# A change to a kernel

A Trainium2 kernel in raw Bass. Each change is traced through the code before it is run; then its result is given, and at the end why.

## The inputs

From the reference program:

~~~python
D_MODEL = 1024
BATCH = 1
SEQ = 256
DEPTH = 2
HEAD_DIM = 64
D_MIX = D_MODEL
SSM_WIDTH = D_MIX // 4
SSM_CH = 16
SSM_GROUPS = SSM_WIDTH // SSM_CH
SSM_STATE = 64
ATTN_HEADS = (D_MIX - SSM_WIDTH) // (2 * HEAD_DIM)
MLA_HEADS = ATTN_HEADS
MLA_NOPE = HEAD_DIM
MLA_ROPE = HEAD_DIM // 2
MLA_V = HEAD_DIM
MLA_Q_RANK = 192
MLA_KV_RANK = 128
NSA_HEADS = ATTN_HEADS
NSA_KV_HEADS = 2
NSA_REP = NSA_HEADS // NSA_KV_HEADS
NSA_DIM = HEAD_DIM
CMP_BLOCK = 32
CMP_STRIDE = 16
SEL_BLOCK = 64
SEL_TOPN = 8
WINDOW = 256
REL_BUCKETS = 32
REL_MAX_DIST = 128
XATTN_HEADS = 4
XATTN_DIM = D_MODEL // XATTN_HEADS
MEM_TOKENS = 256
FF_DENSE = 2816
N_EXPERTS = 8
TOP_K = 2
FF_EXPERT = 3584
Q_BLOCK = 128
ROPE_THETA = 10000.0
EPS = 1e-6
NEG_INF = -1e30
FORCE = 1e9
N_DENSE = (DEPTH + 1) // 2
N_MOE = DEPTH // 2
MLA_WIDTH = MLA_HEADS * MLA_V
NSA_WIDTH = NSA_HEADS * NSA_DIM
IN_COLS = sum(IN_SPLITS)
kernel_name = "hymba_s5_mla_nsa_moe_trunk"
~~~

The reference program's inputs, by name, type and shape:

~~~text
x: float32 [1, 256, 1024]
mem: float32 [1, 256, 1024]
w_in: float32 [2, 1024, 1778]
w_out: float32 [2, 1024, 1024]
mix_norm: float32 [2, 1024]
out_norm: float32 [2, 1024]
ssm_a_re: float32 [2, 16, 64]
ssm_a_im: float32 [2, 16, 64]
ssm_b_re: float32 [2, 16, 64, 16]
ssm_b_im: float32 [2, 16, 64, 16]
ssm_c_re: float32 [2, 16, 16, 64]
ssm_c_im: float32 [2, 16, 16, 64]
ssm_d: float32 [2, 256]
ssm_log_dt: float32 [2, 16]
ssm_w_glu: float32 [2, 256, 256]
mla_q_norm: float32 [2, 192]
mla_w_uq: float32 [2, 192, 576]
mla_kv_norm: float32 [2, 128]
mla_w_ukv: float32 [2, 128, 768]
nsa_cmp_pe: float32 [2, 2, 32, 64]
nsa_cmp_w1: float32 [2, 2, 2048, 64]
nsa_cmp_w2: float32 [2, 2, 64, 64]
rel_bias: float32 [32, 6]
xattn_norm: float32 [2, 1024]
mem_norm: float32 [2, 1024]
xattn_wq: float32 [2, 1024, 1024]
xattn_wkv: float32 [2, 1024, 2048]
xattn_wo: float32 [2, 1024, 1024]
ffn_norm: float32 [2, 1024]
dense_w_gate: float32 [1, 1024, 2816]
dense_w_up: float32 [1, 1024, 2816]
dense_w_down: float32 [1, 2816, 1024]
moe_router: float32 [1, 1024, 8]
moe_w_gate: float32 [1, 8, 1024, 3584]
moe_w_up: float32 [1, 8, 1024, 3584]
moe_w_down: float32 [1, 8, 3584, 1024]
final_norm: float32 [1024]
~~~

## The kernel

This version passes the check below. Parts that the changes do not touch are left out, as marked.

~~~python
import math
from contextlib import ExitStack
import concourse.bass as bass
from concourse import mybir
import numpy as np
ALU = mybir.AluOpType
ACT = mybir.ActivationFunctionType
AX = mybir.AxisListType
F32 = mybir.dt.float32
F32R = mybir.dt.float32r
U32 = mybir.dt.uint32
I32 = mybir.dt.int32
P = 128
D = 1024
KD = D // P
T = 256
TT = T // P
L = 2
NH = 6
HD = 64
# ... lines 21 to 26 left out
FD, FE = 2816, 3584
NE = 8
PIECE = 256
DENSE_PIECES, MOE_PIECES = FD // PIECE, FE // PIECE
EPS = 1e-6
NEG = -1e30
BUCKETS, MAX_DIST = 32, 128
RING = 6
SLOT = 2048
COMMON = 27
DENSE_CHUNKS = 3 * DENSE_PIECES
MOE_CHUNKS = 3 * MOE_PIECES
# ... lines 39 to 48 left out
LPW = _at
C_MIX, C_OUT, C_XN, C_MEM, C_FFN = 0, 8, 16, 24, 32
C_ARE, C_AIM, C_LDT, C_D, C_KVN, C_QN, C_PE = 40, 48, 56, 64, 66, 67, 69
assert C_PE + 2 * NPAIR == LP["cols"][1]
# ... lines 53 to 59 stand in the diff
ROT = 5
JOBS = []
def _job(name, eng, chunk=None):
    JOBS.append((name, eng, chunk))
# ... lines 64 to 114 left out
    _job(f"xw{_i}_1", "dve", 24 + 2 * _i)
for _i in range(4):
    _job(f"fT{_i}", "act")
NAMES = [j[0] for j in JOBS]
# ... lines 119 to 125 stand in the diff
            place[name] = (nc.sbuf_base + 31) // 32 * 32
            return ctx.enter_context(nc.sbuf_tensor(name, shape, dt))
        def over(name, shape, of, at=0):
            return nc.alloc_sbuf_tensor_at(name, shape, F32R, offset=place[of] + 4 * at)
        def sem(name):
            return ctx.enter_context(nc.semaphore(name))
# ... lines 132 to 134 left out
        row = sb("row", [P, TT, D])
        col = sb("col", [P, KD, T])
        memraw = sb("memraw", [P, KD, T])
        btab = sb("btab", [P, NH, T])
        cst = sb("cst", [P, CSW])
        lp = sb("lp", [P, LPW])
# ... lines 141 to 154 left out
        xk = sb("xk", [P, KD, T])
# ... lines 156 to 161 left out
        hid = sb("hid", [HD, 2, 32])
        hidr = sb("hidr", [HD, 96])
        vbd = sb("vbd", [96, 384])
        xc = sb("xc", [P, TT, NH, 16])
        pc = sb("pc", [P, TT, NH, 16])
        eight = sb("eight", [P, 16])
        upper = over("upper", [P, 3, SLOT], "attn")
# ... lines 169 to 181 stand in the diff
            return cst[:, a:a + w]
        def lpv(name):
            a, w = LP[name]
            return lp[:, a:a + w]
        ident = cs("ident")
# ... lines 187 to 189 left out
        half = cs("half")
        cols = lpv("cols")
# ... lines 192 to 204 left out
        bigf = big[:, :, :, :].rearrange("p a b n -> p (a b n)")
# ... lines 206 to 230 left out
        banks = [ctx.enter_context(nc.psum_tensor(f"bank{i}", [P, 512], F32)) for i in range(8)]
# ... lines 232 to 297 left out
        route_pe = lsem("route_pe")
        flag_ready = lsem("flag_ready")
        clear_range = range(min(s.num for s in per_layer), max(s.num for s in per_layer) + 1)
        assert len(clear_range) == len(per_layer)
# ... lines 302 to 314 stand in the diff
            return NAMES.index(name)
        def bank(name):
            return banks[index(name) % ROT]
        def wait_free(eng, name):
# ... lines 319 to 321 left out
            old, by, _ = JOBS[n]
            eng.wait_ge(act_drained if by == "act" else dve_drained, DRAINS[by].index(old) + 1)
        def wait_tile(eng, l, name):
            c = JOBS[index(name)][2]
            if c is None:
                eng.wait_ge(mm_done, PLAIN.index(name) + 1)
            else:
                eng.wait_ge(weights_used, l * LAYER_CHUNKS + RING + c + 1)
        def wait_drained(eng, name):
            by = JOBS[index(name)][1]
            eng.wait_ge(act_drained if by == "act" else dve_drained, DRAINS[by].index(name) + 1)
        def kv_group(i):
            return (i % NH) // 3
        def f32(ap):
            return ap.bitcast(F32)
        def split_product(pe, to, x_up, x_lo, w_up, w_lo, start, stop):
            pe.matmul(to, x_up, w_up, start=start, stop=False, skip_group_check=True)
            pe.matmul(to, x_up, w_lo, start=False, stop=False, skip_group_check=True)
            return pe.matmul(to, x_lo, w_up, start=False, stop=stop, skip_group_check=True)
        def layer_chunk_upper(act, l, c):
            act.wait_ge(landed[c % RING], 16 * (LAYER_CHUNKS // RING * l + c // RING + 1))
# ... lines 343 to 360 left out
        def dense_pe(pe):
            f0 = COMMON
            def part(i, half, n):
# ... lines 364 to 366 left out
                up, lo = upper[:, q % 3, :], lower[:, q % RING, :]
                for t in range(TT):
                    if half == 0 and n is not None:
                        pe.wait_ge(hid_done, TT * (n - 1) + t + 1)
                    for k in range(4):
                        x = slice(t * P, (t + 1) * P)
                        kk = 4 * half + k
# ... lines 374 to 379 left out
            def turn(i, n):
                pe.wait_ge(hid_done, TT * n + TT)
                for f in range(2):
                    for t in range(TT):
                        c = f * T + t * P
                        ins = pe.transpose(banks[2][:, c:c + P], hr[:, i % 2, t, f * P:(f + 1) * P], ident)
                ins.then_inc(hT_tr, 1)
            def down(i, n, start=False, last=False):
                q = f0 + (3 * i + 2 if last else 3 * i + 4)
                pe.wait_ge(split_done, 3 * n + (3 if last else 5))
                pe.wait_ge(hT_done, n + 1)
                up, lo = upper[:, q % 3, :], lower[:, q % RING, :]
                for f in range(2):
                    for t in range(TT):
                        x = slice(f * T + t * P, f * T + (t + 1) * P)
                        for nn in range(2):
                            w = slice(f * 1024 + nn * 512, f * 1024 + (nn + 1) * 512)
                            ins = split_product(pe, banks[3 + 2 * t + nn][:, :], htu[:, i % 2, x], htl[:, i % 2, x],
                                                up[:, w], lo[:, w], start and f == 0, last and f == 1)
                ins.then_inc(weights_used, 1)
            def step(i, n, start=False):
                part(i + 1, 0, n + 1)
                turn(i, n)
                part(i + 1, 1, n + 1)
                down(i, n, start)
# ... lines 405 to 415 left out
            pe.wait_ge(weights_used, RING + LAYER_CHUNKS)
        lg = bigf[:, 3072:3088].rearrange("p (t e) -> p t e", t=TT)
        sel = bigf[:, 3088:3104].rearrange("p (t e) -> p t e", t=TT)
        comb = bigf[:, 3104:3120].rearrange("p (t e) -> p t e", t=TT)
        rank = bigf[:, 3120:3136].rearrange("p (t e) -> p t e", t=TT)
        oh1 = bigf[:, 3136:3152].rearrange("p (t e) -> p t e", t=TT)
        cnt = bigf[:, 3152:3160]
        idf = bigf[:, 3160:3168]
        wd = bigf[:, 3168:3176]
        router = cs("router")
        iota8 = cs("iota8")
        before = cs("before")
        ones = cs("ones")
        def route_on_pe(pe):
# ... lines 430 to 434 left out
            pe.wait_ge(route, 1)
            pe.matmul(banks[6][:, 0:8], before, sel[:, 0, :], start=True, stop=True)
            pe.matmul(banks[6][:, 8:16], before, sel[:, 1, :], start=True, stop=False)
            pe.matmul(banks[6][:, 8:16], ones, sel[:, 0, :], start=False, stop=True)
# ... lines 439 to 444 stand in the diff
        N = MOE_PIECES
        def moe_pe(pe, m, used, first):
# ... lines 447 to 531 stand in the diff
                upper_part(act, landed, COMMON, c, r, weights_used, RING + COMMON if first else RING + COMMON + c - 2 + 6 * r,
                           upper_done)
            def silu(i, n):
                for t in range(TT):
                    if t == 0:
                        act.wait_ge(gu_done, n + 1)
                    else:
                        act.wait_ge(weights_used, RING + COMMON + (2 if isinstance(n, int) and n == 0 else 3 * n + 1))
                    if not (isinstance(n, int) and n == 0):
                        act.wait_ge(hid_done, TT * (n - 1) + t + 1)
                    act.activation(gs[:, i % 2, t, :], banks[t][:, 0:256], ACT.Silu).then_inc(silu_done, 1)
            def copy_units(i, n):
                act.wait_ge(hT_tr, n + 1)
                if not (isinstance(n, int) and n < 2):
                    act.wait_ge(weights_used, RING + COMMON + 3 * n - 1)
                act.activation(htu[:, i % 2, :], banks[2][:, :], ACT.Copy).then_inc(units_upper, 1)
            def step(i, n, r=0, chunks=3):
                copy_units(i, n)
                up(3 * i + 5, r)
                silu(i + 1, n + 1)
                for c in range(1, chunks):
                    up(3 * i + 5 + c, r)
# ... lines 554 to 566 left out
            step(DENSE_PIECES - 2, DENSE_PIECES - 2, chunks=1)
            copy_units(DENSE_PIECES - 1, DENSE_PIECES - 1)
        def moe_act(act, m, used, base, land, first, features):
            def up(c, e, r=0):
# ... lines 571 to 640 stand in the diff
            def product(i, n):
                for t in range(TT):
                    dve.wait_ge(silu_done, TT * n + t + 1)
                    if t == 0 and not (isinstance(n, int) and n < 2):
                        dve.wait_ge(hT_tr, n - 1)
                    dve.tensor_tensor(hr[:, i % 2, t, :], gs[:, i % 2, t, :], banks[t][:, 256:512], ALU.mult).then_inc(hid_done, 1)
            def units(i, n):
                dve.wait_ge(units_upper, n + 1)
                dve.tensor_tensor(htl[:, i % 2, :], banks[2][:, :], f32(htu[:, i % 2, :]), ALU.subtract).then_inc(hT_done, 1)
            def step(i, n, r=0, chunks=3):
                units(i, n)
                low(3 * i + 5, 6 * r)
                product(i + 1, n + 1)
                for c in range(1, chunks):
                    low(3 * i + 5 + c, 6 * r)
            low(0)
            low(1)
            for k in range(4):
# ... lines 659 to 662 left out
                dve.tensor_tensor(w, x, f32(u), ALU.subtract).then_inc(col_split, 1)
# ... lines 664 to 676 left out
            for t in range(TT):
                for n in range(2):
                    hs = h[:, t, n * 512:(n + 1) * 512]
                    dve.tensor_tensor(hs, hs, banks[3 + 2 * t + n][:, :], ALU.add).then_inc(ffn_added, 1)
        def route_on_dve(dve):
            n = [0]
            def link(ins):
                n[0] += 1
                ins.then_inc(ar1, 1)
                dve.wait_ge(ar1, n[0])
# ... lines 687 to 708 left out
            dve.tensor_scalar(flag[0:1, 0:1], eight[0:1, 10:11], float(P) + 0.5, None, ALU.is_gt).then_inc(flag_ready, 1)
# ... lines 710 to 714 left out
            link(dve.tensor_tensor(wd[:, 0:2], wd[:, 0:2], wd[:, 2:4], ALU.mult))
            for t in range(TT):
                link(dve.tensor_scalar(comb[:, t, :], comb[:, t, :], wd[:, t:t + 1], None, ALU.mult))
# ... lines 718 to 800 stand in the diff
            sp.dma_start(row[:, :, :], mem.rearrange("(t p) n -> p t n", p=P)).then_inc(mem_landed, 16)
            sp.dma_start(cst[:, :], consts).then_inc(cst_landed, 16)
            sp.dma_start(bigf[0:33, 0:512], onehot).then_inc(bias_landed, 16)
            sp.dma_start(bigf[0:33, 512:518], relb).then_inc(bias_landed, 16)
            sp.dma_start(h[:, :, :], x.rearrange("(t p) n -> p t n", p=P)).then_inc(x_landed, 16)
            ncols = LP["cols"][1]
            sp.dma_start(lp[:, 0:ncols], lparams[0][:, 0:ncols]).then_inc(cols_landed, 16)
            def stream(first, count, used, land):
                rounds, rest = divmod(count, RING)
                for s in range(RING):
                    sp.wait_ge(used, s + 1)
                    sp.dma_start(ring[:, s, :], weights[first + s]).then_inc(land[s], 16)
                if land is landed:
                    sp.dma_start(lp[:, ncols:], lparams[0][:, ncols:]).then_inc(lp_landed, 16)
                    sp.wait_ge(p_dve, 4 + NH)
                    sp.dma_start(scratch[:, :, :].rearrange("h p n -> p h n"),
                                 bigf[:, 1408:1408 + NH * 384].rearrange("p (h n) -> p h n", h=NH)).then_inc(s_scr, 16)
# ... lines 818 to 820 left out
                with sp.Fori(1, rounds) as r:
                    for s in range(RING):
                        sp.wait_ge(used, r * RING + (s + 1))
                        sp.dma_start(ring[:, s, :], weights[first + r * RING + s]).then_inc(land[s], 16)
                for s in range(rest):
                    sp.wait_ge(used, rounds * RING + s + 1)
                    sp.dma_start(ring[:, s, :], weights[first + rounds * RING + s]).then_inc(land[s], 16)
# ... lines 828 to 838 left out
        def _(pe):
# ... lines 840 to 880 left out
            def split_features_out(name, c):
                up, lo = split_chunk(c)
# ... lines 883 to 889 left out
            def split_tokens_out(stage, c0, x_up, x_lo):
                for part in range(2):
                    up, lo = split_chunk(c0 + part)
                    for t in range(TT):
# ... lines 894 to 896 left out
                        for k in range(4):
                            x, w, kk = slice(t * P, (t + 1) * P), slice(k * 512, (k + 1) * 512), 4 * part + k
# ... lines 899 to 905 left out
            pe.sem_inc(moe[1]["used"], RING)
# ... lines 907 to 1172 left out
            def link(ins):
                seq[0] += 1
                ins.then_inc(act_seq, 1)
                act.wait_ge(act_seq, seq[0])
# ... lines 1177 to 1346 left out
        def _(dve):
            seq = [0]
            def link(ins):
                seq[0] += 1
                ins.then_inc(dve_seq, 1)
                dve.wait_ge(dve_seq, seq[0])
# ... lines 1353 to 1388 left out
            with dve.Fori(0, L) as l:
# ... lines 1390 to 1394 left out
                dt_, x1, th, kk, red, ab, mag, sn, cn, abr, abi, den, nr, fr, fi, tmp = q
# ... lines 1396 to 1479 left out
                wait_tile(dve, l, "hid")
# ... lines 1481 to 1552 left out
                def group_outputs(n):
# ... lines 1554 to 1560 left out
                    for t in range(TT):
# ... lines 1562 to 1564 left out
                        to = row[:, t, a:a + 384]
# ... lines 1566 to 1601 left out
                def transposes_lower(stage, gain, n):
                    for i in range(4):
                        dve.wait_ge(tr_upper, n + i + 1)
                        for k in range(2):
                            kk = 2 * i + k
# ... lines 1607 to 1610 left out
                def add_to_h(stage, chunks):
                    for n in range(2):
                        for c in chunks[n]:
                            layer_chunk_lower(dve, c)
                        for t in range(TT):
                            wait_tile(dve, l, f"{stage}{n}_{t}")
                            hs = h[:, t, n * 512:(n + 1) * 512]
# ... lines 1618 to 1668 left out
            dve.sem_inc(flag_again, 1)
# ... lines 1670 to 1672 left out
            with dve.Else():
                dve.nop()
            for t in range(TT):
                squares(h[:, t, :], bigf[:, t * D:(t + 1) * D], ss[:, t:t + 1]).then_inc(f_dve, 1)
# ... lines 1677 to 1683 stand in the diff
        @block.gpsimd
        def _(pool):
            seq = [0]
            def link(ins):
                seq[0] += 1
                ins.then_inc(pool_seq, 1)
                pool.wait_ge(pool_seq, seq[0])
            def tt(out, a, b, op):
                return pool.tensor_tensor(out, a, b, op)
            def power(a, n, counter):
                tt(rstd[:, a:a + n], ss[:, a:a + n], half[:, 0:1].broadcast_to([P, n]), ALU.pow).then_inc(counter, 1)
# ... lines 1695 to 1697 left out
            with pool.Fori(0, L) as l:
# ... lines 1699 to 1723 left out
                pool.sem_inc(pool_note, 1)
# ... lines 1725 to 1727 left out
                for j in range(8):
# ... lines 1729 to 1735 left out
                    pool.sem_inc(state_ready, 1)
# ... lines 1737 to 1739 left out
                power(0, 2, rstd_ready)
                pool.wait_ge(ss_ready, 5)
                power(0, 2, rstd_ready)
# ... lines 1743 to 1756 stand in the diff
def constants():
    c = np.zeros((P, CSW), np.float32)
    def put(name, a):
        at, w = CS[name]
        c[:a.shape[0], at:at + w] = a
# ... lines 1762 to 1773 left out
    put("ones", np.ones((P, P), np.float32))
    put("iota", np.broadcast_to(np.arange(256, dtype=np.float32), (P, 256)))
    put("iota8", np.broadcast_to(np.arange(8, dtype=np.float32), (P, 8)))
# ... lines 1777 to 1782 stand in the diff
    nf = np.maximum(n, exact).astype(np.float32)
    large = exact + (np.log(nf / np.float32(exact)) / np.float32(math.log(MAX_DIST / exact)) * np.float32(BUCKETS - exact)).astype(np.int32)
    bucket = np.where(n < exact, n, np.minimum(large, BUCKETS - 1))
# ... lines 1786 to 1788 left out
def blocks(w):
    return w.reshape(-1, P, w.shape[-1]).transpose(1, 0, 2)
def pack_weights(a):
    out = np.zeros((CHUNKS, P, SLOT), np.float32)
    c = 0
    def put(x):
        nonlocal c
        x = x.reshape(P, -1)
        out[c, :, :x.shape[1]] = x
        c += 1
    def put_pair(w, n):
# ... lines 1800 to 1818 stand in the diff
        def take(*ranges):
            x = np.concatenate([w[:, s:e] for s, e in ranges], axis=1)
            if x.shape[1] < 256:
# ... lines 1822 to 1838 left out
            put_pair(a["w_out"][l], n)
        for i in range(XH):
            put(blocks(a["xattn_wq"][l][:, i * 256:(i + 1) * 256]))
# ... lines 1842 to 1851 stand in the diff
    out = np.zeros((P, LPW), np.float32)
    def put(name, x, off=0):
        at, w = LP[name]
        x = x.reshape(x.shape[0], -1)
        out[:x.shape[0], at + off:at + off + x.shape[1]] = x
# ... lines 1857 to 1891 left out
def kernel(**inputs):
# ... lines 1893 to 1895 left out
    cst, onehot = constants()
    at, w = CS["router"]
    cst[:, at:at + w] = blocks(a["moe_router"][0]).reshape(P, w)
    relb = np.concatenate([a["rel_bias"], np.full((1, NH), NEG / 8, np.float32)], axis=0)
    arrays = {
        "x": np.ascontiguousarray(a["x"][0]), "mem": np.ascontiguousarray(a["mem"][0]),
        "weights": pack_weights(a), "lparams": np.stack([pack_layer(a, l) for l in range(L)]),
        "consts": cst, "onehot": onehot, "relb": relb, "fgain": a["final_norm"][None, :],
    }
    nc = bacc.Bacc("TRN2", target_bir_lowering=False, num_devices=1)
# ... lines 1906 to 1911 stand in the diff
~~~

## The check

Each version is built for the chip and then run in the instruction-level simulator with its race detector on. The run must end, and the outputs must be finite and agree with the reference within bounds. A version can fail by a data race, a semaphore race, a deadlock, NaN or inf, wrong values, a read of memory that it has not written, or a refusal by the build. The simulator fills memory that was never written with NaN and refuses most reads of bytes that still belong to an earlier tile.

## Change 1, to the kernel above

~~~diff
--- before.py
+++ after.py
@@ -53,7 +53,7 @@
 CS = {}
 _at = 0
 for _n, _w in (("ident", 128), ("cmask", 256), ("rope", 64), ("before", 128), ("ones", 128), ("iota", 256), ("iota8", 8),
-               ("okc", 2), ("vcm", 6), ("half", 4), ("router", 64)):
+               ("okc", 2), ("vcm", 6), ("half", 4), ("router", 64), ("dump", 4)):
     CS[_n] = (_at, _w)
     _at += _w
 CSW = _at
@@ -119,7 +119,7 @@
 assert len(set(NAMES)) == len(NAMES)
 DRAINS = {e: [j[0] for j in JOBS if j[1] == e] for e in ("act", "dve")}
 PLAIN = [j[0] for j in JOBS if j[2] is None]
-def trunk(nc, x, mem, weights, lparams, consts, onehot, relb, fgain, out, scratch):
+def trunk(nc, x, mem, weights, lparams, consts, onehot, relb, fgain, out, scratch, routed, expert_out):
     with ExitStack() as ctx:
         place = {}
         def sb(name, shape, dt=F32):
@@ -169,13 +169,15 @@
         lower = over("lower", [P, RING, SLOT], "ring")
         colu = over("colu", [P, KD, T], "xv")
         coll = over("coll", [P, KD, T], "xk")
-        xeu = over("xeu", [P, KD, P], "xk")
-        xel = over("xel", [P, KD, P], "g")
+        xeu = [over("xeu0", [P, KD, P], "xk"), over("xeu1", [P, KD, P], "col")]
+        xel = [over("xel0", [P, KD, P], "g"), over("xel1", [P, KD, P], "col", KD * P)]
         htu = over("htu", [P, 2, 512], "big", 1024)
         htl = over("htl", [P, 2, 512], "pt")
         colr = over("colr", [P, KD, T], "col")
         xor = over("xor", [P, KD, T], "big", KD * T)
         idx = sb("idx", [P, 8], U32)
+        to_slot = sb("to_slot", [P, 4], U32)
+        from_slot = sb("from_slot", [P, 4], U32)
         flag = sb("flag", [1, 1], I32)
         def cs(name):
             a, w = CS[name]
@@ -302,13 +304,15 @@
         moe = []
         for i in range(2):
             moe.append({n: sem(f"moe{i}_{n}") for n in (
-                "onehot", "gathered", "xe", "oh_t", "oh", "gu", "silu", "hid", "htr", "ht", "down", "y", "scat", "added", "used",
-                "upper", "split", "ht_up", "xe_up")})
+                "onehot", "gathered", "xe", "oh_t", "oh", "silu", "hid", "htr", "ht", "y", "scat", "added", "used",
+                "upper", "split", "ht_up", "xe_up", "index", "sent", "rows0", "rows1", "stored", "ye_free", "fetched",
+                "merged")})
         flag_again = sem("flag_again")
         final_ready = sem("final_ready")
         p_dve, p_act, p_pool, p_pe = sem("p_dve"), sem("p_act"), sem("p_pool"), sem("p_pe")
         f_dve, f_act, f_pool = sem("f_dve"), sem("f_act"), sem("f_pool")
         fg_landed = sem("fg_landed")
+        zeroed = sem("zeroed")
         row_free = sem("row_free")
         landed2 = [sem(f"landed_again{i}") for i in range(RING)]
         def index(name):
@@ -439,6 +443,17 @@
             pe.matmul(banks[6][:, 16:24], ones, sel[:, 0, :], start=True, stop=False)
             pe.matmul(banks[6][:, 16:24], ones, sel[:, 1, :], start=False, stop=True).then_inc(route_pe, 1)
             pe.wait_ge(route, 2)
+        xr = memraw[:, :, :].rearrange("p (b k) n -> p b (k n)", b=2)
+        fetched = lp[:, 128:128 + 4 * D].rearrange("p (j n) -> p j n", j=4)
+        fg = lp[:, 128 + 4 * D:128 + 5 * D]
+        slot8 = bigf[:, 3200:3216].rearrange("p (t e) -> p t e", t=TT)
+        over8 = bigf[:, 3216:3232].rearrange("p (t e) -> p t e", t=TT)
+        base8 = bigf[:, 3232:3240]
+        choice = bigf[:, 3264:3296].rearrange("p (t c e) -> p t c e", t=TT, c=2)
+        picked = bigf[:, 3296:3328].rearrange("p (t c e) -> p t c e", t=TT, c=2)
+        pos4 = bigf[:, 3328:3332]
+        over4 = bigf[:, 3332:3336]
+        src4 = bigf[:, 3336:3340]
         oh = xvf[:, 0:256].rearrange("p (t j) -> p t j", t=TT)
         ohT = xvf[:, 256:512]
         ye = xkf[:, 1024:2048]
@@ -447,85 +462,98 @@
             def operands(c, count):
                 pe.wait_ge(m["split"], count)
                 return upper[:, (first + c) % 3, :], lower[:, (first + c) % RING, :]
-            def part(i, half, e, n=None):
-                c = half if n is None else 3 * i - 1 + half
-                up, lo = operands(c, MOE_CHUNKS * e + (c + 1 if n is None else 3 * n + half))
-                if half == 0 and n is not None and not (isinstance(n, int) and n < 2):
-                    pe.wait_ge(m["hid"], N * e + n - 1)
+            def part(i, half, buf, count):
+                up, lo = operands(3 * i - 1 + half, count)
                 for k in range(4):
                     w = slice(k * 512, (k + 1) * 512)
                     kk = 4 * half + k
-                    ins = split_product(pe, banks[i % 2][:, :], xeu[:, kk, :], xel[:, kk, :], up[:, w], lo[:, w],
+                    ins = split_product(pe, banks[i % 2][:, :], xeu[buf][:, kk, :], xel[buf][:, kk, :], up[:, w], lo[:, w],
                                         half == 0 and k == 0, half == 1 and k == 3)
                 ins.then_inc(used, 1)
-            def turn(i, e, n):
-                pe.wait_ge(m["hid"], N * e + n + 1)
+            def turn(i, g):
+                pe.wait_ge(m["hid"], g + 1)
                 for f in range(2):
                     ins = pe.transpose(banks[2][:, f * P:(f + 1) * P], hr[:, i % 2, 0, f * P:(f + 1) * P], ident)
                 ins.then_inc(m["htr"], 1)
-            def down(i, e, n, start=False, last=False):
-                up, lo = operands(3 * i + 2 if last else 3 * i + 4, MOE_CHUNKS * e + 3 * n + (3 if last else 5))
-                pe.wait_ge(m["ht"], N * e + n + 1)
+            def down(i, g, start=False, stop=False, final=False):
+                up, lo = operands(3 * i + 2 if final else 3 * i + 4, 3 * g + (3 if final else 5))
+                pe.wait_ge(m["ht"], g + 1)
                 for f in range(2):
                     x = slice(f * P, (f + 1) * P)
                     for nn in range(2):
                         w = slice(f * 1024 + nn * 512, f * 1024 + (nn + 1) * 512)
                         ins = split_product(pe, banks[3 + nn][:, :], htu[:, i % 2, x], htl[:, i % 2, x], up[:, w], lo[:, w],
-                                            start and f == 0, last and f == 1)
+                                            start and f == 0, stop and f == 1)
                 ins.then_inc(used, 1)
-            def gather(e):
-                pe.wait_ge(m["onehot"], e + 1)
+            def gather_first():
+                pe.wait_ge(m["onehot"], 1)
                 for k in range(KD):
                     for t in range(TT):
                         ins = pe.matmul(banks[5 + k // 4][:, (k % 4) * P:(k % 4 + 1) * P], row[:, t, k * P:(k + 1) * P], oh[:, t, :],
                                         start=(t == 0), stop=(t == TT - 1))
                 ins.then_inc(m["gathered"], 1)
-            def turn_onehot(e):
-                pe.wait_ge(m["added"], 4 * e + 1)
+            def turn_rows(e, buf, loads):
+                pe.wait_ge(m[f"rows{buf}"], 16 * loads)
+                pe.wait_ge(m["xe"], e)
+                for k in range(KD):
+                    ins = pe.transpose(banks[5 + k // 4][:, (k % 4) * P:(k % 4 + 1) * P], xr[:, buf, k * P:(k + 1) * P], ident)
+                ins.then_inc(m["gathered"], 1)
+            def turn_onehot():
+                pe.wait_ge(m["onehot"], 2)
                 for t in range(TT):
                     ins = pe.transpose(banks[7][:, t * P:(t + 1) * P], oh[:, t, :], ident)
                 ins.then_inc(m["oh_t"], 1)
-            def scatter(e):
-                pe.wait_ge(m["y"], e + 1)
-                pe.wait_ge(m["oh"], e + 1)
+            def scatter_last():
+                pe.wait_ge(m["y"], NE + 1)
+                pe.wait_ge(m["oh"], 1)
                 for t in range(TT):
                     for nn in range(2):
                         q = 2 * t + nn
                         pe.matmul(banks[(5, 6, 7, 2)[q]][:, :], ohT[:, t * P:(t + 1) * P], ye[:, nn * 512:(nn + 1) * 512],
                                   start=True, stop=True).then_inc(m["scat"], 1)
-            def step(i, e, n, start=False):
-                part(i + 1, 0, e, n + 1)
-                turn(i, e, n)
-                part(i + 1, 1, e, n + 1)
-                down(i, e, n, start)
-            def pieces(e, boundary):
-                part(1, 0, e, 1)
-                turn_onehot(e)
-                turn(0, e, 0)
-                part(1, 1, e, 1)
-                down(0, e, 0, start=True)
-                step(1, e, 1)
+            def step(i, e, n, buf, after, start=False, stop=False):
+                g = N * e + n
+                part(i + 1, 0, after, 3 * g + 3)
+                turn(i, g)
+                part(i + 1, 1, after, 3 * g + 4)
+                if start:
+                    pe.wait_ge(m["y"], e + 1)
+                down(i, g, start, stop)
+            def expert(e, buf, loads=None):
+                step(0, e, 0, buf, buf, start=True)
+                step(1, e, 1, buf, buf)
                 with pe.Fori(1, N // 2 - 1) as r:
-                    step(0, e, 2 * r)
-                    step(1, e, 2 * r + 1)
-                step(N - 2, e, N - 2)
-                turn(N - 1, e, N - 1)
-                if boundary:
-                    gather(e + 1)
-                down(N - 1, e, N - 1, last=True)
-            gather(0)
+                    step(0, e, 2 * r, buf, buf)
+                    step(1, e, 2 * r + 1, buf, buf)
+                if loads is not None:
+                    turn_rows(e + 1, 1 - buf, loads)
+                else:
+                    turn_onehot()
+                step(0, e, N - 2, buf, buf)
+                if loads is not None:
+                    pe.wait_ge(m["xe"], e + 2)
+                    step(1, e, N - 1, buf, 1 - buf, stop=True)
+                else:
+                    turn(1, N * e + N - 1)
+                    down(1, N * e + N - 1, stop=True, final=True)
+            gather_first()
             pe.wait_ge(m["xe"], 1)
-            part(0, 0, 0)
-            part(0, 1, 0)
-            with pe.Fori(0, NE - 1) as e:
-                pieces(e, True)
-                pe.wait_ge(m["xe"], e + 2)
-                part(0, 0, e + 1)
-                part(0, 1, e + 1)
-                scatter(e)
-            pieces(NE - 1, False)
-            scatter(NE - 1)
-            pe.wait_ge(m["added"], 4 * NE + 1)
+            for half in range(2):
+                pe.wait_ge(m["split"], half + 1)
+                up, lo = upper[:, (first + half) % 3, :], lower[:, (first + half) % RING, :]
+                for k in range(4):
+                    w = slice(k * 512, (k + 1) * 512)
+                    kk = 4 * half + k
+                    ins = split_product(pe, banks[0][:, :], xeu[0][:, kk, :], xel[0][:, kk, :], up[:, w], lo[:, w],
+                                        half == 0 and k == 0, half == 1 and k == 3)
+                ins.then_inc(used, 1)
+            with pe.Fori(0, NE // 2 - 1) as pair:
+                expert(2 * pair, 0, pair + 1)
+                expert(2 * pair + 1, 1, pair + 1)
+            expert(NE - 2, 0, NE // 2)
+            expert(NE - 1, 1)
+            scatter_last()
+            pe.wait_ge(m["added"], 4)
         def dense_act(act, features):
             def up(c, r=0):
                 first = c < 3 and isinstance(r, int)
@@ -571,70 +599,64 @@
                 free = base + MOE_CHUNKS * e + c - 2 + 6 * r
                 upper_part(act, land, first, c, e * (MOE_CHUNKS // RING) + r, used,
                            base if isinstance(e, int) and isinstance(r, int) and e == 0 and c < 3 else free, m["upper"])
-            def silu(i, e, n):
-                act.wait_ge(used, base + e * MOE_CHUNKS + (2 if isinstance(n, int) and n == 0 else 3 * n + 1))
-                if not (isinstance(n, int) and n < 2):
-                    act.wait_ge(m["hid"], N * e + n - 1)
+            def silu(i, g):
+                act.wait_ge(used, base + (2 if isinstance(g, int) and g == 0 else 3 * g + 1))
                 act.activation(gs[:, i % 2, 0, :], banks[i % 2][:, 0:256], ACT.Silu).then_inc(m["silu"], 1)
-            def copy_units(i, e, n):
-                act.wait_ge(m["htr"], N * e + n + 1)
-                if not (isinstance(n, int) and n < 2):
-                    act.wait_ge(used, base + e * MOE_CHUNKS + 3 * n - 1)
+            def copy_units(i, g):
+                act.wait_ge(m["htr"], g + 1)
                 act.activation(htu[:, i % 2, 0:256], banks[2][:, 0:256], ACT.Copy).then_inc(m["ht_up"], 1)
-            def copy_onehot(e):
-                act.wait_ge(m["oh_t"], e + 1)
+            def copy_onehot():
+                act.wait_ge(m["oh_t"], 1)
                 act.activation(ohT, banks[7][:, 0:256], ACT.Copy).then_inc(m["oh"], 1)
-            def gathered(e):
+            def gathered(e, buf):
                 act.wait_ge(m["gathered"], e + 1)
                 for k in range(KD):
-                    act.activation(xeu[:, k, :], banks[5 + k // 4][:, (k % 4) * P:(k % 4 + 1) * P], ACT.Copy,
+                    act.activation(xeu[buf][:, k, :], banks[5 + k // 4][:, (k % 4) * P:(k % 4 + 1) * P], ACT.Copy,
                                    scale=cols[:, C_FFN + k:C_FFN + k + 1]).then_inc(m["xe_up"], 1)
-            def step(i, e, n, r=0):
-                copy_units(i, e, n)
-                up(3 * i + 5, e, r)
-                silu(i + 1, e, n + 1)
-                up(3 * i + 6, e, r)
-                up(3 * i + 7, e, r)
-            def pieces(e, more):
-                copy_units(0, e, 0)
-                copy_onehot(e)
-                up(5, e)
-                silu(1, e, 1)
-                up(6, e)
-                up(7, e)
+            def expert_rows(e, chunks):
+                act.wait_ge(used, base + chunks)
+                act.wait_ge(m["ye_free"], e + 1)
+                for nn in range(2):
+                    ins = act.activation(ye[:, nn * 512:(nn + 1) * 512], banks[3 + nn][:, :], ACT.Copy)
+                ins.then_inc(m["y"], 1)
+            def step(i, e, n, r=0, c=None, chunks=3):
+                c = 3 * i + 5 if c is None else c
+                g = N * e + n
+                copy_units(i, g)
+                up(c, e, r)
+                silu(i + 1, g + 1)
+                for j in range(1, chunks):
+                    up(c + j, e, r)
+            def expert(e, buf, more=True):
+                step(0, e, 0)
                 step(1, e, 1)
                 with act.Fori(1, N // 2 - 1) as r:
                     step(0, e, 2 * r, r)
                     step(1, e, 2 * r + 1, r)
-                copy_units(0, e, N - 2)
-                up(3 * N - 1, e)
-                silu(1, e, N - 1)
                 if more:
-                    up(0, e + 1)
-                copy_units(1, e, N - 1)
-                if more:
-                    up(1, e + 1)
-                    gathered(e + 1)
-                act.wait_ge(used, base + e * MOE_CHUNKS + MOE_CHUNKS)
-                for nn in range(2):
-                    ins = act.activation(ye[:, nn * 512:(nn + 1) * 512], banks[3 + nn][:, :], ACT.Copy)
-                ins.then_inc(m["y"], 1)
-                if more:
-                    up(2, e + 1)
+                    gathered(e + 1, 1 - buf)
+                    step(0, e, N - 2, c=3 * (N - 2) + 5)
+                    step(1, e, N - 1, c=3 * (N - 1) + 5)
+                    expert_rows(e, MOE_CHUNKS * e + 3 * N + 2)
+                else:
+                    copy_onehot()
+                    step(0, e, N - 2, c=3 * (N - 2) + 5, chunks=1)
+                    copy_units(1, N * e + N - 1)
+                    expert_rows(e, MOE_CHUNKS * e + MOE_CHUNKS)
+            act.sem_inc(m["y"], 1)
             up(0, 0)
             up(1, 0)
             features()
             up(2, 0)
-            gathered(0)
-            silu(0, 0, 0)
+            gathered(0, 0)
+            silu(0, 0)
             up(3, 0)
             up(4, 0)
-            with act.Fori(0, NE - 1) as e:
-                pieces(e, True)
-                silu(0, e + 1, 0)
-                up(3, e + 1)
-                up(4, e + 1)
-            pieces(NE - 1, False)
+            with act.Fori(0, NE // 2 - 1) as pair:
+                expert(2 * pair, 0)
+                expert(2 * pair + 1, 1)
+            expert(NE - 2, 0)
+            expert(NE - 1, 1, more=False)
         def dense_dve(dve):
             def low(c, n=0):
                 lower_part(dve, COMMON, c, upper_done, c + 1 + n, split_done)
@@ -718,83 +740,142 @@
                 link(dve.scalar_tensor_tensor(comb[:, t, :], oh1[:, t, :], wd[:, 2 + t:3 + t], comb[:, t, :], ALU.mult, ALU.add))
         def moe_dve(dve, m, tile, first, routing):
             places = cs("iota")[:, tile * P:(tile + 1) * P]
-            def onehot(e):
-                for t in range(TT):
-                    ins = dve.tensor_scalar(oh[:, t, :], places, rank[:, t, bass.ds(e, 1)], sel[:, t, bass.ds(e, 1)],
-                                            ALU.is_equal, ALU.mult)
+            def onehot_first():
+                for t in range(TT):
+                    ins = dve.tensor_scalar(oh[:, t, :], places, rank[:, t, 0:1], sel[:, t, 0:1], ALU.is_equal, ALU.mult)
                 ins.then_inc(m["onehot"], 1)
-            def gathered(e):
+            def gathered(e, buf):
                 for k in range(KD):
                     if k % 4 == 0:
                         dve.wait_ge(m["xe_up"], KD * e + k + 4)
-                    ins = dve.scalar_tensor_tensor(xel[:, k, :], banks[5 + k // 4][:, (k % 4) * P:(k % 4 + 1) * P],
-                                                   cols[:, C_FFN + k:C_FFN + k + 1], f32(xeu[:, k, :]), ALU.mult, ALU.subtract)
+                    ins = dve.scalar_tensor_tensor(xel[buf][:, k, :], banks[5 + k // 4][:, (k % 4) * P:(k % 4 + 1) * P],
+                                                   cols[:, C_FFN + k:C_FFN + k + 1], f32(xeu[buf][:, k, :]), ALU.mult, ALU.subtract)
                 ins.then_inc(m["xe"], 1)
             def low(c, e, n=0):
                 lower_part(dve, first, c, m["upper"], MOE_CHUNKS * e + c + 1 + n, m["split"])
-            def product(i, e, n):
-                dve.wait_ge(m["silu"], N * e + n + 1)
-                if not (isinstance(n, int) and n < 2):
-                    dve.wait_ge(m["htr"], N * e + n - 1)
+            def product(i, g):
+                dve.wait_ge(m["silu"], g + 1)
                 dve.tensor_tensor(hr[:, i % 2, 0, :], gs[:, i % 2, 0, :], banks[i % 2][:, 256:512], ALU.mult).then_inc(m["hid"], 1)
-            def units(i, e, n):
-                dve.wait_ge(m["ht_up"], N * e + n + 1)
+            def units(i, g):
+                dve.wait_ge(m["ht_up"], g + 1)
                 dve.tensor_tensor(htl[:, i % 2, 0:256], banks[2][:, 0:256], f32(htu[:, i % 2, 0:256]),
                                   ALU.subtract).then_inc(m["ht"], 1)
-            def step(i, e, n, r=0):
-                units(i, e, n)
-                low(3 * i + 5, e, 6 * r)
-                product(i + 1, e, n + 1)
-                low(3 * i + 6, e, 6 * r)
-                low(3 * i + 7, e, 6 * r)
-            def next_onehot(e):
-                dve.wait_ge(m["oh_t"], e + 1)
-                onehot(e + 1)
-            def pieces(e, more):
+            def step(i, e, n, r=0, c=None, chunks=3):
+                c = 3 * i + 5 if c is None else c
+                g = N * e + n
+                units(i, g)
+                low(c, e, 6 * r)
+                product(i + 1, g + 1)
+                for j in range(1, chunks):
+                    low(c + j, e, 6 * r)
+            def merge(j):
+                t, c = j % TT, j // TT
+                dve.wait_ge(m["fetched"], 64)
+                if c:
+                    dve.wait_ge(m["merged"], j - TT + 1)
+                w = wd[:, 2 + t:3 + t] if c == 0 else wd[:, t:t + 1]
+                dve.scalar_tensor_tensor(h[:, t, :], fetched[:, 2 * t + c, :], w, h[:, t, :], ALU.mult, ALU.add).then_inc(m["merged"], 1)
+            def expert(e, buf):
                 step(0, e, 0)
-                if more:
-                    next_onehot(e)
                 step(1, e, 1)
                 with dve.Fori(1, N // 2 - 1) as r:
                     step(0, e, 2 * r, r)
                     step(1, e, 2 * r + 1, r)
-                units(0, e, N - 2)
-                low(3 * N - 1, e)
-                product(1, e, N - 1)
-                if more:
-                    low(0, e + 1)
-                units(1, e, N - 1)
-                if more:
-                    low(1, e + 1)
-                    gathered(e + 1)
-                    low(2, e + 1)
-            def add(e):
+                gathered(e + 1, 1 - buf)
+                step(0, e, N - 2, c=3 * (N - 2) + 5)
+                step(1, e, N - 1, c=3 * (N - 1) + 5)
+            def expert_last(e):
+                step(0, e, 0)
+                step(1, e, 1)
+                with dve.Fori(1, N // 2 - 3) as r:
+                    step(0, e, 2 * r, r)
+                    step(1, e, 2 * r + 1, r)
+                for n in range(N - 6, N - 2):
+                    step(n % 2, e, n, c=3 * n + 5)
+                    merge(n - (N - 6))
+                step(0, e, N - 2, c=3 * (N - 2) + 5, chunks=1)
+                units(1, N * e + N - 1)
+            def add_last():
+                dve.wait_ge(m["merged"], 4)
                 for t in range(TT):
                     for nn in range(2):
                         q = 2 * t + nn
-                        dve.wait_ge(m["scat"], 4 * e + q + 1)
+                        dve.wait_ge(m["scat"], q + 1)
                         hs = h[:, t, nn * 512:(nn + 1) * 512]
-                        dve.scalar_tensor_tensor(hs, banks[(5, 6, 7, 2)[q]][:, :], comb[:, t, bass.ds(e, 1)], hs,
+                        dve.scalar_tensor_tensor(hs, banks[(5, 6, 7, 2)[q]][:, :], comb[:, t, NE - 1:NE], hs,
                                                  ALU.mult, ALU.add).then_inc(m["added"], 1)
-            dve.sem_inc(m["added"], 1)
             low(0, 0)
             low(1, 0)
             routing()
-            onehot(0)
+            onehot_first()
             low(2, 0)
-            gathered(0)
-            product(0, 0, 0)
+            gathered(0, 0)
+            product(0, 0)
             low(3, 0)
             low(4, 0)
-            with dve.Fori(0, NE - 1) as e:
-                pieces(e, True)
-                product(0, e + 1, 0)
-                low(3, e + 1)
-                add(e)
-                low(4, e + 1)
-            pieces(NE - 1, False)
-            add(NE - 1)
-            dve.wait_ge(m["added"], 4 * NE + 1)
+            with dve.Fori(0, NE // 2 - 1) as pair:
+                expert(2 * pair, 0)
+                expert(2 * pair + 1, 1)
+            expert(NE - 2, 0)
+            expert_last(NE - 1)
+            add_last()
+            dve.wait_ge(m["added"], 4)
+        def moe_pool(pool, m, tile):
+            places = cs("iota")[:, tile * P:(tile + 1) * P]
+            n = [0]
+            def link(ins):
+                n[0] += 1
+                ins.then_inc(m["index"], 1)
+                pool.wait_ge(m["index"], n[0])
+            def load(e):
+                pool.dma_start(xr[:, e % 2, :], routed[e * P:(e + 1) * P, :]).then_inc(m[f"rows{e % 2}"], 16)
+            pool.sem_inc(m["ye_free"], 1)
+            pool.wait_ge(m["onehot"], 1)
+            pool.tensor_scalar(over8, rank, float(P) - 0.5, None, ALU.is_lt if tile else ALU.is_ge)
+            pool.tensor_copy(choice[:, :, 0, :], oh1)
+            pool.tensor_tensor(choice[:, :, 1, :], sel, oh1, ALU.subtract)
+            link(pool.tensor_scalar(base8, iota8, float(P), -float(P) * tile, ALU.mult, ALU.add))
+            link(pool.tensor_tensor(slot8, rank, base8.unsqueeze(1).broadcast_to([P, TT, 8]), ALU.add))
+            def pick(to, values):
+                for t in range(TT):
+                    ins = pool.tensor_tensor(picked[:, t], choice[:, t], values[:, t, :].unsqueeze(1).broadcast_to([P, 2, 8]), ALU.mult)
+                link(ins)
+                for w in (4, 2, 1):
+                    link(pool.tensor_tensor(picked[:, :, :, 0:w], picked[:, :, :, 0:w], picked[:, :, :, w:2 * w], ALU.add))
+                link(pool.tensor_copy(to.rearrange("p (t c) -> p t c", t=TT), picked[:, :, :, 0]))
+            pick(pos4, slot8)
+            pick(over4, over8)
+            link(pool.tensor_tensor(src4, cs("dump"), pos4, ALU.subtract))
+            link(pool.tensor_tensor(src4, src4, over4, ALU.mult))
+            link(pool.tensor_tensor(pos4, pos4, src4, ALU.add))
+            link(pool.tensor_copy(to_slot[:, :], pos4))
+            link(pool.tensor_scalar(src4, pos4, float((NE - 1) * P) - 0.5, float(NE * P), ALU.is_ge, ALU.mult))
+            link(pool.tensor_tensor(src4, src4, pos4, ALU.max))
+            link(pool.tensor_scalar(src4, src4, float(NE * P), None, ALU.min))
+            link(pool.tensor_copy(from_slot[:, :], src4))
+            for t in range(TT):
+                for c in range(2):
+                    j = 2 * t + c
+                    pool.indirect_dma_start(routed[:, :], bass.IndirectOffsetOnAxis(ap=to_slot[:, j:j + 1], axis=0),
+                                            row[:, t, :], None).then_inc(m["sent"], 16)
+            pool.wait_ge(m["sent"], 64)
+            load(1)
+            load(2)
+            pool.wait_ge(m["gathered"], 1)
+            for t in range(TT):
+                ins = pool.tensor_scalar(oh[:, t, :], places, rank[:, t, NE - 1:NE], sel[:, t, NE - 1:NE], ALU.is_equal, ALU.mult)
+            ins.then_inc(m["onehot"], 1)
+            for e in range(NE - 1):
+                pool.wait_ge(m["gathered"], e + 2)
+                if e + 3 < NE:
+                    load(e + 3)
+                pool.wait_ge(m["y"], e + 2)
+                pool.dma_start(expert_out[e * P:(e + 1) * P, :], ye).then_inc(m["stored"], 16)
+                pool.wait_ge(m["stored"], 16 * (e + 1))
+                pool.sem_inc(m["ye_free"], 1)
+            for j in range(4):
+                pool.indirect_dma_start(fetched[:, j, :], None, expert_out[:, :],
+                                        bass.IndirectOffsetOnAxis(ap=from_slot[:, j:j + 1], axis=0)).then_inc(m["fetched"], 16)
         block = ctx.enter_context(nc.Block())
         @block.sync
         def _(sp):
@@ -1677,7 +1758,6 @@
             dve.wait_ge(f_dve, 2)
             mean_eps(0, 2, D).then_inc(f_dve, 1)
             dve.wait_ge(fg_landed, 16)
-            fg = memraw[:, 0:4, :].rearrange("p k n -> p (k n)")
             for t in range(TT):
                 dve.wait_ge(f_act, t + 1)
                 tt(row[:, t, :], row[:, t, :], fg, ALU.mult).then_inc(final_ready, 1)
@@ -1743,14 +1823,27 @@
                 with pool.If(l == 0):
                     pool.wait_ge(act_drained, len(DRAINS["act"]))
                     pool.dma_start(lp[:, :], lparams[1]).then_inc(next_lp_landed, 16)
+                    gz = g[:, :, :, :].rearrange("p a b n -> p (a b n)")
+                    pool.memset(gz, 0.0).then_inc(zeroed, 1)
+                    pool.wait_ge(zeroed, 1)
+                    pool.dma_start(routed[0:NE * P, :].rearrange("(e p) n -> p e n", p=P),
+                                   gz.unsqueeze(1).broadcast_to([P, NE, D])).then_inc(zeroed, 16)
+                    pool.dma_start(expert_out[NE * P:NE * P + 1, :], gz[0:1, :]).then_inc(zeroed, 16)
+                    pool.wait_ge(zeroed, 33)
                     pool.wait_ge(next_lp_landed, 16)
                 with pool.Else():
-                    pool.nop()
+                    pool.dma_start(fg, fgain.broadcast_to([P, D])).then_inc(fg_landed, 16)
+                    moe_pool(pool, moe[0], 0)
                 pool.wait_ge(arrived, 3 * l + 3)
                 pool.sem_inc(pool_note, 1)
                 pool.sem_clear(clear_range)
                 pool.sem_inc(go, 1)
-            pool.dma_start(memraw[:, 0:4, :].rearrange("p k n -> p (k n)"), fgain.broadcast_to([P, D])).then_inc(fg_landed, 16)
+            pool.wait_ge(flag_again, 1)
+            v = pool.value_load(flag[0:1, 0:1], min_val=0, max_val=1)
+            with pool.If(v == 1):
+                moe_pool(pool, moe[1], 1)
+            with pool.Else():
+                pool.nop()
             pool.wait_ge(f_dve, 3)
             power(0, 2, f_pool)
             pool.wait_ge(fg_landed, 16)
@@ -1777,6 +1870,7 @@
     put("okc", np.stack([(p >= 31), np.ones(P)], axis=1).astype(np.float32))
     put("vcm", (p[:96, None] // 16 == np.arange(NH)[None, :]).astype(np.float32))
     put("half", np.full((P, 4), -0.5, np.float32))
+    put("dump", (NE * P + P * np.arange(4)[None, :] + p[:, None]).astype(np.float32))
     dist = 255 - np.arange(384)
     exact = BUCKETS // 2
     n = np.maximum(dist, 0)
@@ -1800,19 +1894,21 @@
         b = blocks(w[:, n * 512:(n + 1) * 512])
         put(b[:, 0:4])
         put(b[:, 4:8])
-    def ffn(wg, wu, wd, pieces):
-        def gu(i):
+    def ffn(experts, pieces):
+        def gu(e, i):
             s = slice(i * PIECE, (i + 1) * PIECE)
+            wg, wu, _ = experts[e]
             b = np.concatenate([blocks(wg[:, s]), blocks(wu[:, s])], axis=2)
             put(b[:, 0:4])
             put(b[:, 4:8])
-        def down(i):
-            put(blocks(wd[i * PIECE:(i + 1) * PIECE]))
-        gu(0)
-        for i in range(pieces - 1):
-            gu(i + 1)
-            down(i)
-        down(pieces - 1)
+        def down(e, i):
+            put(blocks(experts[e][2][i * PIECE:(i + 1) * PIECE]))
+        flat = [(e, i) for e in range(len(experts)) for i in range(pieces)]
+        gu(*flat[0])
+        for now, after in zip(flat, flat[1:]):
+            gu(*after)
+            down(*now)
+        down(*flat[-1])
     for l in range(L):
         w = a["w_in"][l]
         kv = 992
@@ -1842,10 +1938,10 @@
         for n in range(2):
             put_pair(a["xattn_wo"][l], n)
         if l % 2 == 0:
-            ffn(a["dense_w_gate"][l // 2], a["dense_w_up"][l // 2], a["dense_w_down"][l // 2], DENSE_PIECES)
+            ffn([(a["dense_w_gate"][l // 2], a["dense_w_up"][l // 2], a["dense_w_down"][l // 2])], DENSE_PIECES)
         else:
-            for e in range(NE):
-                ffn(a["moe_w_gate"][l // 2][e], a["moe_w_up"][l // 2][e], a["moe_w_down"][l // 2][e], MOE_PIECES)
+            ffn([(a["moe_w_gate"][l // 2][e], a["moe_w_up"][l // 2][e], a["moe_w_down"][l // 2][e]) for e in range(NE)],
+                MOE_PIECES)
     assert c == CHUNKS
     return out
 def pack_layer(a, l):
@@ -1906,6 +2002,8 @@
     t = {k: nc.dram_tensor(f"in_{k}", v.shape, F32, kind="ExternalInput").ap() for k, v in arrays.items()}
     out = nc.dram_tensor("out_0", (T, D), F32, kind="ExternalOutput").ap()
     scratch = nc.dram_tensor("skewed_bias", (NH, P, 384), F32, kind="Internal").ap()
-    trunk(nc, t["x"], t["mem"], t["weights"], t["lparams"], t["consts"], t["onehot"], t["relb"], t["fgain"], out, scratch)
+    routed = nc.dram_tensor("routed_rows", ((NE + 4) * P, D), F32, kind="Internal").ap()
+    expert_out = nc.dram_tensor("expert_rows", (NE * P + 1, D), F32, kind="Internal").ap()
+    trunk(nc, t["x"], t["mem"], t["weights"], t["lparams"], t["consts"], t["onehot"], t["relb"], t["fgain"], out, scratch, routed, expert_out)
     r = run_bass_kernel_spmd(nc, [{f"in_{k}": v for k, v in arrays.items()}], core_ids=[0])
     return r.results[0]["out_0"].reshape(1, T, D)
~~~

### Trace

1. Hunks in order.
- `CS` gains `dump`, 4 columns.
- `trunk` gains DRAM `routed` and `expert_out`.
- `xeu` and `xel` become pairs; the second pair overlays `col`. `to_slot` and `from_slot` are new.
- Semaphores: `gu` and `down` go; `index, sent, rows0, rows1, stored, ye_free, fetched, merged` come, with `zeroed`.
- Views: `xr` on `memraw`; `fetched` and `fg` on `lp`; eight scratch views at `bigf` 3200 to 3339.
- `moe_pe`, `moe_act`, `moe_dve` are rewritten; `moe_pool` is new.
- Final `fg` moves. The pool loop gets zero fill, the `fg` load and `moe_pool`; afterwards a conditional second pass.
- The host adds `dump`, cross-expert weight order and DRAM sizes of 1536 and 1025 rows.

2. Weight order. N = 14 and MOE_CHUNKS = 42. The flat packing is gu(0), then gu(g+1), down(g), and finally down(111). Gate-up of piece g is chunks 3g-1 and 3g; down(g) is 3g+4; the last is chunk 335. `part` waits for 3g+3 and 3g+4, and `down` for 3g+5. The final `down` has g=111: count 336, slot 3·1+2=5, and 335 mod 6 = 5. At a boundary, g=13 uses chunks 41, 42 and 46, and later slots agree because 42 is a multiple of 6.

3. Producers of chunks. The start gives 0..4; step n gives 3n+5..3n+7. The r loop is n=2..11, reaching 40; n=12 gives 41..43 and n=13 gives 44..46. The next expert starts at local 5, global 47, so there is no gap. The last expert stops at 41 through `chunks=1` on both ACT and DVE. DVE's shorter loop r=1..3 covers n=2..7, then 8..11 unrolled with `c=3*n+5`. Upper slot reuse waits for c-2 uses, which is the use of chunk c-3.

4. Removed waits. Can `silu(g)` overwrite `gs` before product g-2 ends? It waits for `used` at 3g+1, set by half 1 of part g, which PE issues after `turn(g-1)` waited `hid >= g`. Matmuls complete in program order, so that suffices; the same line covers `hr`. Bank g+1's overwrite follows turn(g-1) too. `copy_units(g)` waits for `htr >= g+1`, whose transpose follows down(g-1), so down(g-2) no longer reads `htu`. Bank 2 is free for turn(g) since down(g-1) waited `ht >= g`.

5. Accumulator handover. Down of piece 13 leaves the count at 44, exactly `MOE_CHUNKS*e+3*N+2` for e=0. ACT copies banks 3 and 4, and `y` goes from 1 to 2. PE's first down of expert 1 waits `y >= 2`. Middle, e=3: PE waits 4 and expert 2's copy made it 4. The last scatter needs 9, equal to 1+8. ACT has already produced the chunks of piece 13 and copied its units before `expert_rows`, so PE can finish its down without a cycle.

6. `ye`. ACT waits `ye_free >= e+1`; the initial increment gives 1. Pool waits `y >= e+2`, stores, waits `stored >= 16*(e+1)`, then increments. For e=7 it needs 8, which is 1+7. Each store is alone in flight, so no partial counts mix.

7. Row loads. Load(1), load(2) precede; load(e+3) follows `gathered >= e+2`, which proves the same-parity half was transposed. Counts: e=0 reads rows1 at 16, e=1 rows0 at 16, e=6 rows1 at 64 from loads 1, 3, 5, 7. Banks 5 and 6 are protected by `wait_ge(m["xe"], e)`, called with e+1. PE waits `xe >= e+2` before switching buffers. The old `xeu` buffer was last read in the previous expert's n=12 step.

8. Is load(4) blocked by a store in a cycle? It needs expert 0 stored and is consumed at the end of expert 3, so no cycle. The final gather needs `gathered >= 8` and `y >= 8`, both reached during or before expert 7's start; merges occur at n=8..11 of expert 7.

9. One-hot. Pool waits `gathered >= 1` before rewriting `oh`, and `onehot` becomes 2. PE waits 2, ACT copies to `ohT`, and scatter waits `oh >= 1`. Bank 7 is then free. Bank 2 is last read by units(111), waited by the final down.

10. Index arithmetic. Slot = rank + 128e - 128·tile. Overflow goes to 1024+128j+p, at most 1535, inside 1536 rows. Destinations are unique within and across the four scatters, which matters as the Trainium skill's DMA page says duplicates in one indirect scatter lose a writer. Source: positions from 896 become min(max(1024, pos), 1024)=1024, the zero row; others stay. Rows 896..1023 of `expert_out` are never written, and never indexed. Unfilled `routed` rows below 1024 are zeroed.

11. Pool chains. `over8` and the two `choice` writes are unlinked, then `base8` is linked. Each Q7 core runs its own instructions in order and completion joins all cores; every operand stays in its partition. Later dependent operations all pass `link`. No pool operand is in PSUM.

12. Merge. j=0,1 use `wd[:,2+t]` with c=0, the `oh1` choice; j=2,3 use `wd[:,t]`. This matches `oh1 * wd[2+t] + comb * wd[t]` if the pre-scaled `comb` is the second choice; those lines are left out. `merged` orders j=2 after 0; `add_last` waits 4.

13. `lp` reuse. Does the `fg` load at l=1 hit live parameters? It comes after `ss_ready >= 5` and the second `power`; `cols` sits below 128 if `NPAIR` is 16, and `fg` begins at 4224. Remaining readers and `LPW` are left out. `fetched` is written only after the experts' work. `memraw` is overwritten after routing, so cross attention has passed.

14. Zero fill. Pool memsets `g`, waits 1, issues two DMAs and waits 33. The full count means both landed. The Trainium skill's DMA rules want a dedicated semaphore that is 0 at first DMA use; here it is 1. That is a hazard to weigh, though the arithmetic is unambiguous. `g` must have 1024 elements per partition; its shape is left out. `xel` over `g` beside live `gs` in the old expert code shows `g` is separate from the FFN buffers.

15. Second pass. Pool waits `flag_again`, then moe[1]'s semaphores begin fresh. DVE already waited `fetched`, so routed and index buffers are free. Stale routed rows are finite and their outputs unfetched. `fg` lies beyond `fetched`, hence survives. Skipping takes the Else nop.

16. Space and semaphores. Growth is 16 bytes of `cst` and two tiny tiles. Semaphores grow by 2·6+1 = 13; the total cannot be formed.

17. Weighing: no printed count fails. The riskiest new access is the four scatters to `routed` in flight together; they are disjoint, and `wait_ge(m["sent"], 64)` closes them against loads. Residual risks are how `zeroed` is treated and the unseen shapes of `g` and `lp`. A pass is forecast.

Verdict before the run: it passes the check (chance of passing: 73 in 100).

### Result

The version was refused by the build.

~~~text
AssertionError: tensor_tensor on nc.gpsimd: max with in0 dt.float32, in1 dt.float32 and out dt.float32 has no Pool-engine datapath: with a floating-point out the Pool engine runs only pow, or add, subtract and mult on floating-point inputs (neuron-cc: NCC_IBIR766 "the Pool engine only supports pow/add/subtract/mult for float TensorTensor", or NCC_IXCG966 / NCC_IXCG083 when in0 is a 32- or 64-bit integer); use nc.vector.tensor_tensor
  line 2007, in kernel: trunk(nc, t["x"], t["mem"], t["weights"], t["lparams"], t["consts"], t["onehot"], t["relb"], t["fgain"], out, scratch, routed, expert_out)
  line 1764, in trunk: @block.gpsimd
  line 1836, in _: moe_pool(pool, moe[0], 0)
  line 853, in moe_pool: link(pool.tensor_tensor(src4, src4, pos4, ALU.max))
~~~

## Trying a fix

The message refuses a Pool `tensor_tensor` with `ALU.max`: both inputs and the output are `dt.float32`, and for a floating-point output the Pool engine runs only pow, add, subtract and mult. Line 853 in `moe_pool` is `link(pool.tensor_tensor(src4, src4, pos4, ALU.max))`, reached through `moe_pool(pool, moe[0], 0)`. Change 1 added it. The line before makes `src4` 1024 where `pos4` is at least 895.5 and 0 elsewhere; max and then min with 1024 select the zero row or keep the position. A repair must make that selection with permitted operations. The form `pos4 + over4 * (1024 - pos4)` does so and stays on Pool, whose order with the index DMAs is kept. `over4` is free after its linked product. The other printed Pool `tensor_tensor` calls of `moe_pool` use add, subtract or mult.

~~~diff
--- before.py
+++ after.py
@@ -850,7 +850,8 @@
             link(pool.tensor_tensor(pos4, pos4, src4, ALU.add))
             link(pool.tensor_copy(to_slot[:, :], pos4))
-            link(pool.tensor_scalar(src4, pos4, float((NE - 1) * P) - 0.5, float(NE * P), ALU.is_ge, ALU.mult))
-            link(pool.tensor_tensor(src4, src4, pos4, ALU.max))
-            link(pool.tensor_scalar(src4, src4, float(NE * P), None, ALU.min))
+            link(pool.tensor_scalar(over4, pos4, float((NE - 1) * P) - 0.5, None, ALU.is_ge))
+            link(pool.tensor_scalar(src4, pos4, -1.0, float(NE * P), ALU.mult, ALU.add))
+            link(pool.tensor_tensor(src4, src4, over4, ALU.mult))
+            link(pool.tensor_tensor(src4, src4, pos4, ALU.add))
             link(pool.tensor_copy(from_slot[:, :], src4))
             for t in range(TT):
~~~

Every replaced operation has a form that the build already accepted earlier in `moe_pool`. Values are whole numbers below 1536, so the float arithmetic is exact and gives 1024 or the unchanged position. One more `link` raises `index` consistently, and no space is added. The first fault stopped the build early, so the indirect DMAs, the mixed count in `zeroed`, the left-out shapes and the race detector remain untested. These risks make a pass only somewhat more likely than not. Chance of passing: 60 in 100.

The patched version stopped with an error in the simulator.

~~~text
RuntimeError: Attempt to update semaphore #226 zeroed in software dma but it must start at 0 and instead its value is 1
~~~

### A second try, on top of the first

The first fault is gone: the build now accepts `moe_pool`, and the run shows a second fault that the refusal had hidden. The simulator stops on semaphore #226, `zeroed`, because software DMA updates it while its value is 1 and it must start at 0. Change 1 writes `pool.memset(gz, 0.0).then_inc(zeroed, 1)` and then gives the same semaphore to the two zero-fill DMAs from Pool, so their first update finds 1; the final wait for 33 is 1 + 16 + 16. Step 14 weighed this mixed use as a hazard. The memset needs a compute semaphore of its own, and `zeroed` must count only the DMAs, to 32. The memset still has to be complete before a DMA reads `g`, so its wait stays. The other printed DMA semaphores of the change, `rows0`, `rows1`, `sent`, `stored`, `fetched` and `fg_landed`, receive only DMA increments.

~~~diff
--- before.py
+++ after.py
@@ -314,4 +314,5 @@
         fg_landed = sem("fg_landed")
         zeroed = sem("zeroed")
+        fill_ready = sem("fill_ready")
         row_free = sem("row_free")
         landed2 = [sem(f"landed_again{i}") for i in range(RING)]
@@ -1826,10 +1827,10 @@
                     pool.dma_start(lp[:, :], lparams[1]).then_inc(next_lp_landed, 16)
                     gz = g[:, :, :, :].rearrange("p a b n -> p (a b n)")
-                    pool.memset(gz, 0.0).then_inc(zeroed, 1)
-                    pool.wait_ge(zeroed, 1)
+                    pool.memset(gz, 0.0).then_inc(fill_ready, 1)
+                    pool.wait_ge(fill_ready, 1)
                     pool.dma_start(routed[0:NE * P, :].rearrange("(e p) n -> p e n", p=P),
                                    gz.unsqueeze(1).broadcast_to([P, NE, D])).then_inc(zeroed, 16)
                     pool.dma_start(expert_out[NE * P:NE * P + 1, :], gz[0:1, :]).then_inc(zeroed, 16)
-                    pool.wait_ge(zeroed, 33)
+                    pool.wait_ge(zeroed, 32)
                     pool.wait_ge(next_lp_landed, 16)
                 with pool.Else():
~~~

`zeroed` is 0 at its first DMA and reaches 32 only when both transfers have landed, while `fill_ready` orders the memset before them. The patch takes one more semaphore; `zeroed` is #226 and few are declared after it, so 256 likely suffice. The run stopped in layer 0, so the scatters, the fetches, the overlays on `lp`, `memraw` and `col` and the second pass have not yet run. A further hidden fault is the main risk. Chance of passing: 62 in 100.

The patched version passed the check.

The run confirms that the patched version builds, finishes without a reported race and agrees with the reference; it was not run on a chip. The patches cure both faults for the check and give up no part of the change. The second text's "a compute semaphore of its own" is stronger than the rule: the memset's increment only has to go to a semaphore that no software DMA updates. The result does not show whether the conditional second pass, `moe_pool(pool, moe[1], 1)`, ran.

## Why change 1 failed

The rule that decides the first refusal comes from the message: a Pool `tensor_tensor` with a floating-point output runs pow, or add, subtract and mult on floating-point inputs. `ALU.max` is outside that set. Before the change no `moe_pool` existed, and the one-hot work of the experts was done by DVE.

The second rule comes from the run: a semaphore that a software DMA updates must be 0 when the first DMA updates it. The increment of the memset broke it, although the wait for the sum was sound as arithmetic. Before the change neither the zero fill nor `zeroed` existed. Two DMAs may share the semaphore, as the patched version shows, when the count starts at 0 and the wait is for both.

On a chip. The build refuses this version, so no program exists and nothing reaches a chip.

The trace in hindsight. Step 10 went wrong by omission. It evaluated "min(max(1024, pos), 1024)=1024" as arithmetic and never asked whether Pool can execute the `max`. Step 11 looked at the same chain but checked only ordering and memory, ending with "No pool operand is in PSUM". The diff prints the engine, the operation and the operands, which are views of `bigf`, and this is the only `tensor_tensor` in `moe_pool` whose operation is not add, subtract or mult.

Step 14 found the second fault, then let it go as "a hazard to weigh" because "the arithmetic is unambiguous". The rule is about the value at the first DMA, not about the sum, and the simulator enforced it once the build went through. It alone would have justified a forecast of failure. In the patched version the memset increments `fill_ready`, and `zeroed` counts 32 from the two DMAs alone.

Step 2 also names a wrong chunk. It says that g=13 uses chunks 41, 42 and 46, but by its own formula 3g+4 the down chunk of piece 13 is 43. The code agrees: `step(1, e, N - 1, ...)` takes local chunk 3·1+4=7, and both 43 and 7 are 1 mod 6, while 46 is 4. The count of 44 in step 5 is the right one, and the slip did not affect the verdict.

Step 13 says that `fetched` is written only after the experts' work. Pool issues those fetches once it has stored the rows of expert 6, while expert 7 may still be running, and DVE merges them in the middle of expert 7. The overlay needs that nobody still reads or writes what lay in those columns of `lp`.

To carry over. When a change moves index or elementwise arithmetic onto the Pool engine, check the ALU operation of each new float `tensor_tensor` against what that engine runs (pow, add, subtract, mult by this message), not only its operands' memory and its result. Also check that a semaphore that a software DMA updates is 0 at its first DMA use; a rule that the trace finds broken decides the verdict, even where the counts add up.
